# A change to a kernel

A Trainium2 kernel in raw Bass. Each change is traced through the code before it is run; then its result is given, and at the end why.

## The inputs

From the reference program:

~~~python
D_MODEL = 1024
BATCH = 1
SEQ = 2048
DEPTH = 1
DEC_BATCH = 8
DEC_SEQ = 8
PAST_LEN = 2048
PAGE_SIZE = 128
CONV_DIM = 1024
CONV_WIDTH = 3
N_HEADS = 8
N_KV_HEADS = 2
HEAD_DIM = 128
ATT_DIM = N_HEADS * HEAD_DIM
N_IDX_HEADS = 8
IDX_DIM = 64
TOPK_MAX = 256
Q_BLOCK = 128
EPS = 1e-6
NEG_INF = -1e30
kernel_name = "gated_conv_dsa_parallel_hybrid_step"
_drawn_inputs = setup_inputs
def setup_inputs(seed: int = 0) -> dict:
    key = jax.random.key(seed)
    ks = jax.random.split(key, 24)
    f32 = jnp.float32
    n_pages = PAST_LEN // PAGE_SIZE
    n_used = DEC_BATCH * n_pages
    n_phys = n_used + max(1, n_used // 4)
    p_cols = int(sum(_proj_sizes()))
    page_table = jax.random.permutation(ks[0], n_phys)[:n_used].reshape(DEC_BATCH, n_pages).astype(jnp.int32)
    nrm = lambda k, shape, s: jax.random.normal(k, shape, f32) * s
    return {
        "x_prompt": nrm(ks[1], (BATCH, SEQ, D_MODEL), 1.0),
        "x_sample": nrm(ks[2], (DEC_BATCH, DEC_SEQ, D_MODEL), 1.0),
        "c_prompt": nrm(ks[3], (BATCH, D_MODEL), 1.0),
        "c_sample": nrm(ks[4], (DEC_BATCH, D_MODEL), 1.0),
        "cache_k": nrm(ks[5], (DEPTH, n_phys, PAGE_SIZE, N_KV_HEADS, HEAD_DIM), 1.0),
        "cache_v": nrm(ks[6], (DEPTH, n_phys, PAGE_SIZE, N_KV_HEADS, HEAD_DIM), 1.0),
        "cache_kidx": nrm(ks[7], (DEPTH, n_phys, PAGE_SIZE, IDX_DIM), 1.0),
        "state_conv": nrm(ks[8], (DEPTH, DEC_BATCH, CONV_WIDTH - 1, CONV_DIM), 1.0),
        "page_table": page_table,
        "norm_g": 1.0 + nrm(ks[9], (DEPTH, D_MODEL), 0.05),
        "w_mod": nrm(ks[10], (DEPTH, D_MODEL, 3 * D_MODEL), 0.5 * D_MODEL ** -0.5),
        "b_mod": nrm(ks[11], (DEPTH, 3 * D_MODEL), 0.02),
        "w_in": nrm(ks[12], (DEPTH, D_MODEL, p_cols), D_MODEL ** -0.5),
        "conv_w": nrm(ks[13], (DEPTH, CONV_WIDTH, CONV_DIM), CONV_WIDTH ** -0.5),
        "q_norm": 1.0 + nrm(ks[14], (DEPTH, HEAD_DIM), 0.05),
        "k_norm": 1.0 + nrm(ks[15], (DEPTH, HEAD_DIM), 0.05),
        "w_proj_a": nrm(ks[16], (DEPTH, CONV_DIM, D_MODEL), CONV_DIM ** -0.5),
        "w_proj_b": nrm(ks[17], (DEPTH, ATT_DIM, D_MODEL), ATT_DIM ** -0.5),
        "w_out": nrm(ks[18], (DEPTH, D_MODEL, D_MODEL), D_MODEL ** -0.5),
    }
def setup_inputs(seed=0):
    import zlib
    import numpy as np
    out = dict(_drawn_inputs(seed))
    spreads = {}
    factors = {'cache_k': 6.474, 'cache_v': 5.188, 'cache_kidx': 5.534, 'q_norm': 8.0}
    for name, (base, spread) in spreads.items():
        noise = np.random.default_rng([zlib.crc32(name.encode()), seed]).standard_normal(out[name].shape)
        drawn = base * np.exp(spread * noise) if base else spread * noise
        out[name] = __import__('jax').numpy.asarray(drawn.astype(out[name].dtype))
    for name, factor in factors.items():
        out[name] = (out[name] * factor).astype(out[name].dtype)
    return out
~~~

## The kernel

This version passes the check below. Parts that the changes do not touch are left out, as marked.

~~~python
from contextlib import ExitStack
import numpy as np
import concourse.bass as bass
from concourse import mybir
F32, F32R = mybir.dt.float32, mybir.dt.float32r
BF16, F16 = mybir.dt.bfloat16, mybir.dt.float16
U32, I32 = mybir.dt.uint32, mybir.dt.int32
ALU = mybir.AluOpType
ACT = mybir.ActivationFunctionType
AX_X = mybir.AxisListType.X
P = 128
D = 1024
SEQ = 2048
NSEQ, NNEW = 8, 8
# ... lines 15 to 19 left out
HEADS, KV, HD = 8, 2, 128
IH, ID = 8, 64
# ... lines 22 to 24 left out
TILE = 512
TILES = SEQ // TILE
BLOCKS = TILE // P
KC = D // P
NS = NSEQ * NNEW
# ... lines 30 to 32 left out
SIZES = [("uh", 1024), ("ub", 1024), ("uc", 1024), ("za", 1024), ("q", 1024), ("k", 256), ("v", 256),
         ("qi", 512), ("ki", 64), ("wi", 8), ("zb", 1024), ("ga", 1024), ("gb", 1024)]
OFFSET = {}
_at = 0
# ... lines 37 to 44 stand in the diff
OUT_B = [("pb", f) for f in range(KC)]
OUT_Y = [("wo", f) for f in range(KC)]
GEMMS = [(t, n, f) for t in range(TILES) for n, f in PROJ_A + PROJ_B + OUT_B + OUT_Y]
WEIGHTS = len(GEMMS) // TILES
def parts(t):
    return ("P", "S") if t == 0 else ("P",)
PRODUCTS = [(j, p) for j, (t, n, f) in enumerate(GEMMS) for p in parts(t)]
PBANK = {jp: i % 4 for i, jp in enumerate(PRODUCTS)}
# ... lines 53 to 55 left out
    def mark(self, *event):
        self.n += self.by
        self.values[event] = self.n
        return self.sem, self.by
    def at(self, *event):
        return self.sem, self.values[event] if self.known else 1
    def end(self):
        return self.sem, max(self.values.values(), default=1)
def program(nc, ins, outs, plan):
    known = bool(plan)
    ctx = ExitStack()
    def signal(name, by=1):
        return Signal(ctx.enter_context(nc.semaphore(name)), plan.setdefault(name, {}), known, by)
    banks = plan.setdefault("banks", {})
    def bank(*key):
        return banks[key] if known else 4
# ... lines 72 to 74 left out
        at = cursor[0]
# ... lines 76 to 78 left out
    def at(name, shape, dt, offset):
        return nc.alloc_sbuf_tensor_at(name, shape, dt, offset=offset)
    def own(name, shape, dt=F32):
        size = int(np.prod(shape[1:])) * (2 if dt in (BF16, F16) else 4)
        return at(name, shape, dt, region(size))
    rKT, rV, rKH, rKL = region(16384), region(16384), region(8192), region(8192)
    rH, rW, rB, rM, rS = region(32768), region(24576), region(32768), region(16384), region(32768)
    KT = at("KT", [P, KV, SEQ], F32, rKT)
    V = at("V", [P, SEQ // P, KV * HD], F32, rV)
    KIH = at("KIH", [P, SEQ], F32R, rKH)
    KIL = at("KIL", [P, SEQ], F32R, rKL)
    HTH = at("HTH", [P, KC, TILE], F32R, rH)
    HTL = at("HTL", [P, KC, TILE], F32R, rH + 16384)
    LP = at("LP", [P, 2, 2, SEQ], F32, rH)
    BBH = at("BBH", [P, KC, TILE], F32R, rH)
    BBL = at("BBL", [P, KC, TILE], F32R, rH + 16384)
# ... lines 95 to 97 left out
    XN = at("XN", [P, BLOCKS, D], F32, rB)
    SQ = [at(f"SQ{i}", [P, TILE], F32, rB + 2048 * i) for i in range(2)]
    RS = [at(f"RS{i}", [P, TILE], F32, rB + 2048 * (2 + i)) for i in range(2)]
# ... lines 101 to 107 stand in the diff
    GB = at("GB", [P, KC, TILE], F32, rB + 16384)
    KLOW = at("KLOW", [P, KV, SEQ], F32R, rKT)
    KHIGH = at("KHIGH", [P, KV, SEQ], F32R, rB + 16384)
    XR = [at(f"XR{i}", [P, BLOCKS, P], F32, rB + 16384 + 2048 * i) for i in range(2)]
    YO = [at(f"YO{i}", [P, BLOCKS, P], F32, rB + 20480 + 2048 * i) for i in range(2)]
    QI = at("QI", [P, IH, TILE], F32R, rM)
    BB = at("BB", [P, HEADS, TILE], F32, rM)
    SC = at("SC", [P, BLOCKS, SEQ], F32, rS)
    MGH = at("MGH", [P, KC, TILE], F32R, rS)
    MGL = at("MGL", [P, KC, TILE], F32R, rS + 16384)
    MW = [at(f"MW{i}", [P, KC, P], F32, rS + 4096 * i) for i in range(8)]
    U = own("U", [P, TILE + 2])
    rT = region(5 * 2048)
    T = [at(f"T{i}", [P, TILE], F32, rT + 2048 * i) for i in range(5)]
# ... lines 122 to 130 left out
    BD = own("BD", [P, TILE], F16)
    ident = own("ident", [P, P])
    ones = own("ones", [P, P])
    COL = own("COL", [P, 58])
# ... lines 135 to 140 stand in the diff
    MROW = [PFX, T[1]]
    def small(a, n):
        return SMALL[:, a:a + n]
    SS, SV, RT, R1, R2 = small(0, 4), small(4, 4), small(8, 4), small(12, 4), small(16, 4)
    EPSC = small(20, 1)
    LO, HI, MID, CNT, NEED, ABS = (small(24 + 6 * i, 5) for i in range(6))
    PM = small(60, 16).rearrange("p (u h c) -> p u h c", u=2, h=2)
# ... lines 148 to 168 left out
    sT = [at(f"sT{i}", [P, NS], F32, rV + 7168 + 256 * i) for i in range(5)]
    sU = at("sU", [P, NSEQ, NNEW + 2], F32, rV + 8448)
    sYT = [at(f"sYT{i}", [P, NS], F32, rV + 8832 + 256 * i) for i in range(2)]
    sKO = at("sKO", [NS, KV * HD], F32, rV + 9344)
    sKIO = at("sKIO", [NS, ID], F32, rV + 10368)
    sQT = at("sQT", [P, NS], F32, rV + 10624)
# ... lines 175 to 178 left out
    sRS = [at(f"sRS{i}", [P, NS], F32, rV + 13696 + 256 * i) for i in range(2)]
    sAS = at("sAS", [P, 8, NS], F32, rV + 14208)
# ... lines 181 to 211 left out
    ps = [ctx.enter_context(nc.psum_tensor(f"ps{i}", [P, TILE], F32)) for i in range(8)]
# ... lines 213 to 217 left out
        signal(n) for n in ("biased", "conv_t", "conv_store", "constants_v", "xs_mod"))
# ... lines 219 to 242 left out
    q_out = [signal(f"q_out{i}", 16) for i in range(2)]
    ma_out = [signal(f"ma_out{i}", 16) for i in range(2)]
    y_out = [signal(f"y_out{i}", 16) for i in range(2)]
    k_out, ki_out, v_out, s_out = (signal(n, 16) for n in ("k_out", "ki_out", "v_out", "s_out"))
# ... lines 247 to 251 left out
    x_t, x_mod, h_high, h_ready = (signal(n) for n in ("x_t", "x_mod", "h_high", "h_ready"))
    w_high, w_split = signal("w_high"), signal("w_split")
    product, evac = signal("product"), signal("evac")
# ... lines 255 to 260 stand in the diff
    u_ready, taps, conv, ba_high, ba_ready, gate_mul = (
        signal(n) for n in ("u_ready", "taps", "conv", "ba_high", "ba_ready", "gate_mul"))
    qk, logits, row_max, expd, diag, p_t, p_copy, p_copy_a, pv, rb, rb_copy, attn, attn_z = (
        signal(n) for n in ("qk", "logits", "row_max", "expd", "diag", "p_t", "p_copy", "p_copy_a", "pv", "rb",
                            "rb_copy", "attn", "attn_z"))
# ... lines 266 to 273 left out
        signal(n) for n in ("s_bx_copy", "s_kt", "s_kt_act", "s_kt_dve", "s_qk", "s_row_max", "s_exp", "s_pt",
                            "s_pt_copy", "s_scaled", "s_pv", "s_turned", "s_attn", "s_attn_z"))
# ... lines 276 to 280 left out
    def width(i):
        return (i + 1) * P
    def pieces(w):
        return [(c, min(TILE, w - c)) for c in range(0, w, TILE)]
# ... lines 285 to 292 left out
    UNITS = [(b, pr) for b in range(BLOCKS) for pr in range(HEADS // 2)]
# ... lines 294 to 300 left out
        before = p_use(t, u, c) - 3
        if before >= 0 and PT_USES[before][0] == t:
            engine.wait_ge(*pv.at(*PT_USES[before]))
    scores = lambda t: SC0 if t == 0 else SC
# ... lines 305 to 311 stand in the diff
    @block.sync
    def _(sp):
        def load_w(j):
            if j >= len(GEMMS):
                return
            if j >= 3:
                sp.wait_ge(*product.at(j - 3, last_part(GEMMS[j - 3][0])))
# ... lines 319 to 348 left out
        for a, n, src in ((0, 8, row("norm_g")), (8, 24, row("b_mod")),
                          (32, 24, ins["conv_w"][0].rearrange("w (k p) -> (w k) p", p=P)),
                          (56, 1, ins["q_norm"]), (57, 1, ins["k_norm"])):
# ... lines 352 to 367 left out
        def store_a(t, i):
            n, f = PROJ_A[i]
            r = slice(t * TILE, (t + 1) * TILE)
            if n == "ki":
                sp.wait_ge(*a_done.at(t, i, "P"))
                sp.dma_start(outs["kidx_prompt"][0, 0, r].rearrange("(b p) d -> p b d", p=P), KIO[:, :, :]
                             ).then_inc(*ki_out.mark(t))
            if n == "k":
                sp.wait_ge(*a_done.at(t, i, "P"))
                sp.dma_start(outs["k_prompt"][0, 0, r, f].rearrange("(b p) d -> p b d", p=P), KO[:, :, :]
                             ).then_inc(*k_out.mark(t, f))
            if n == "v":
                sp.wait_ge(*a_done.at(t, i, "P"))
# ... lines 381 to 387 stand in the diff
                name, src = ("k_sample", sKO) if n == "k" else ("v_sample", sV)
                sp.dma_start(outs[name][0].rearrange("s t h d -> (s t) (h d)"), src[:, :]).then_inc(*s_out.mark(n))
            if t == 0 and n == "ki":
                sp.wait_ge(*a_done.at(t, i, "S"))
                sp.dma_start(outs["kidx_sample"][0].rearrange("s t d -> (s t) d"), sKIO[:, :]).then_inc(*s_out.mark(n))
        def load_q(t, u):
            b, pr = UNITS[u]
            if u >= 2:
                sp.wait_ge(*qk.at(t, u - 2))
            elif u == 0:
# ... lines 398 to 400 left out
                sp.wait_ge(*q_out[0].at(t, 6))
                sp.wait_ge(*q_out[1].at(t, 7))
# ... lines 403 to 412 left out
        for t in range(TILES):
            first = t * (len(GEMMS) // TILES)
            if t == 0:
                store_w(0)
                store_w(1)
# ... lines 418 to 424 stand in the diff
            for i in range(len(PROJ_B)):
                j = first + len(PROJ_A) + i
                if j + 3 not in AFTER_PAGES:
# ... lines 428 to 434 left out
                if n == "pa":
                    sp.wait_ge(*gate_mul.at(t, f, "P"))
                    sp.dma_start(ma_scratch[t, f], T[3 + f % 2][:, :]).then_inc(*ma_out[f % 2].mark(t, f))
                n, f = GEMMS[j - 1][1:]
                if n == "gb":
                    sp.wait_ge(*evac.at(j - 1, "P"))
# ... lines 441 to 494 left out
    def _(act):
# ... lines 496 to 504 left out
        def norm(t):
# ... lines 506 to 513 left out
            for p in parts(t):
                v, r, n = (SV, RT, P) if p == "P" else (NEED[:, 1:2], NEED[:, 2:3], NS)
                act.wait_ge(*var.at(t, p))
                act.activation(r[0:n], v[0:n], ACT.Sqrt).then_inc(*root_x.mark(t, p))
        def modulate(t):
            if t == 0:
                act.wait_ge(*mod_ready.at("AM"))
            for k in range(KC):
# ... lines 522 to 526 left out
                act.activation(T[3 + k % 2][:, :], ps[bank("x_t", t, k)][:, :], ACT.Identity,
                               bias=MOD[:, k, 0:1], scale=AM[:, k, 0:1]).then_inc(*x_mod.mark(t, k))
        def parts_out(t, j):
            if t == 0:
                act.wait_ge(*s_parts.at(j))
                act.activation(sRAW[:, :, :].rearrange("p l c -> p (l c)"), ps[bank("parts", j)][:, 0:2 * P], ACT.Copy
                               ).then_inc(*s_parts_copy.mark(j))
# ... lines 534 to 582 stand in the diff
                for w in (2, 1, 0):
                    if w == 0:
                        if f:
                            act.wait_ge(*ba_ready.at(t, f - 1, p))
                    if p == "P":
                        src, dst = U[:, w:w + TILE], (T[0], T[2], T[1])[w][:, :]
                    else:
                        src, dst = sU[:, :, w:w + NNEW], s3((sT[0], sT[2], sT[1])[w][:, :])
                    ins_ = act.activation(dst, src, ACT.Copy, scale=COL[:, 32 + 8 * w + f:33 + 8 * w + f])
                ins_.then_inc(*taps.mark(t, f, p))
        def branch_high(f):
            for p in parts(t):
                act.wait_ge(*conv.at(t, f, p))
                if f == 0 and p == "P":
                    act.wait_ge(*q_out[0].at(t, HEADS - 2))
                    act.wait_ge(*q_out[1].at(t, HEADS - 1))
# ... lines 599 to 605 left out
        def evac_b(t, i, j):
            n, f = PROJ_B[i]
            for p in parts(t):
# ... lines 609 to 613 left out
                if n == "uh":
# ... lines 615 to 618 left out
                    dst = tt[1][:, :]
                elif n == "uc":
                    dst = tt[2][:, :]
                elif n == "ub":
                    dst = tt[3][:, :]
                elif n == "za":
                    dst, func = tt[4][:, :], ACT.Silu
                elif n == "ga":
# ... lines 627 to 630 left out
                    dst, func = tt[1 + f % 2][:, :], ACT.Sigmoid
                elif n == "pa":
                    if f >= 2 and p == "P":
                        act.wait_ge(*ma_out[f % 2].at(t, f - 2))
                    dst = tt[3 + f % 2][:, :]
                elif n == "zb":
                    dst, func = (SZB if p == "P" else sSZB)[:, f, :], ACT.Silu
                else:
                    dst, func = (GB if p == "P" else sGB)[:, f, :], ACT.Sigmoid
# ... lines 640 to 775 left out
        def evac_c(t, n, f, j):
            for p in parts(t):
# ... lines 778 to 780 left out
                if n == "pb":
                    if f >= 2:
                        act.wait_ge(*mg_ready.at(t, f - 2, p))
                    act.activation((T if p == "P" else sT)[3 + f % 2][:, :], src, ACT.Copy).then_inc(*evac.mark(j, p))
                elif p == "P":
                    if f >= 2:
                        act.wait_ge(*y_t.at(t, f - 2, p))
                    act.activation(T[1 + f % 2][:, :], src, ACT.Copy, scale=MOD[:, 16 + f, 0:1]).then_inc(*evac.mark(j, p))
                else:
                    if f >= 2:
                        act.wait_ge(*y_t.at(t, f - 2, p))
                    act.activation(sYT[f % 2][:, :], src, ACT.Copy).then_inc(*evac.mark(j, p))
# ... lines 793 to 796 left out
        for t in range(TILES):
            j = len(GEMMS) // TILES * t
# ... lines 799 to 810 stand in the diff
                if t and i == len(PROJ_B) - 1:
                    query_high(t, 0)
# ... lines 813 to 862 left out
    def _(pe):
        freed = {}
# ... lines 865 to 869 left out
        def aux(*key):
            b = 4 + count[0] % around[0]
            count[0] += 1
            banks[key] = b
            claim(b)
            return b
        def mm(out, lhsT, rhs, start=True, stop=True, **more):
            return pe.matmul(out, lhsT, rhs, start=start, stop=stop, **more)
        def turn(out, in_):
            n = in_.shape[0]
            a = in_.base_partition() if callable(in_.base_partition) else in_.base_partition
            return pe.transpose(out, in_, ident[a:a + n, a:a + n])
# ... lines 882 to 911 left out
        freed[4] = prep_c.at("rows")
        freed[5] = prep_c.at("c")
        freed[6] = prep_c.at("state")
        freed[7] = mod_ready.at("AM")
        def turn_x(t):
            pe.wait_ge(*xnorm.at(t, last_part(t)))
# ... lines 918 to 923 left out
            if t == 0:
                b = aux("x_t", t, "S")
                for k in range(KC):
                    ins_ = turn(ps[b][:, k * NS:(k + 1) * NS], sXN[:, k * P:(k + 1) * P])
                ins_.then_inc(*x_t.mark(t, "S"))
# ... lines 929 to 935 stand in the diff
                operand = {"pa": sBA, "pb": sBB2, "wo": sMG}.get(n, sHT)
                b = aux("parts", j)
                for k in range(KC):
                    if (n, f) == PROJ_A[0]:
                        pe.wait_ge(*h_ready.at(t, "S"))
                    elif f == 0 and n in ("pa", "pb", "wo"):
                        pe.wait_ge(*operand_ready(t, n, k, "S"))
                    ins_ = mm(ps[b][:, 0:2 * P], operand[:, k, :], WLH[j % 3][:, :, k, :], k == 0, k == KC - 1)
                ins_.then_inc(*s_parts.mark(j))
                freed[b] = s_parts_copy.at(j)
            hi, lo = {"pa": (BAH, BAL), "pb": (BBH, BBL), "wo": (MGH, MGL)}.get(n, (HTH, HTL))
            b = PBANK[j, "P"]
            claim(b)
            for k in range(KC):
                if (n, f) == PROJ_A[0]:
                    pe.wait_ge(*h_ready.at(t, k, "P"))
                elif f == 0 and n in ("pa", "pb", "wo"):
                    pe.wait_ge(*operand_ready(t, n, k, "P"))
                out = ps[b][:, :]
# ... lines 955 to 961 stand in the diff
                b = PBANK[j, "S"]
                claim(b)
                mm(ps[b][:, 0:NS], sRAW[:, 0, :], PAIR[:, :]).then_inc(*product.mark(j, "S"))
                freed[b] = evac.at(j, "S")
        def after_a(t, i, j):
# ... lines 967 to 978 stand in the diff
                    b = aux("aux", t, i, p)
                    for blk in range(blocks):
                        ins_ = turn(ps[b][0:rows, blk * P:(blk + 1) * P], src[:, blk * rows:(blk + 1) * rows])
                    ins_.then_inc(*aux_done.mark(t, i, p))
                    freed[b] = a_done.at(t, i, p)
                elif n == "ki":
# ... lines 985 to 987 left out
                    if p == "P":
                        for blk in range(BLOCKS):
                            ins_ = turn(ps[b][:, 256 + 8 * blk:264 + 8 * blk], src[ID:ID + IH, blk * P:(blk + 1) * P])
                        ins_.then_inc(*aux_done.mark(t, i, p))
                        freed[b] = a_done.at(t, i, p)
                    else:
                        pe.wait_ge(*w8_ready.at(t, p))
                        b2 = aux("w_rows", t)
                        for h in range(IH):
                            ins_ = mm(ps[b2][:, h * NS:(h + 1) * NS], ident[0:IH, h:h + 1].to_broadcast([IH, P]), sW8[:, 0:NS])
                        ins_.then_inc(*aux_done.mark(t, i, p))
                        freed[b] = a_done.at(t, i, p)
# ... lines 1000 to 1005 stand in the diff
                pe.wait_ge(*kt_ready.at(t, f, p))
                b = aux("kT", t, f, p)
                blocks, rows = (BLOCKS, P) if p == "P" else (1, NS)
                for blk in range(blocks):
                    src = KT[:, f, t * TILE + blk * P:t * TILE + (blk + 1) * P] if p == "P" else sKT[:, f, :]
# ... lines 1011 to 1028 stand in the diff
                sample_logits(s, c)
            for s, c in sample_groups(i):
                pe.wait_ge(*kx_dup.at(s))
# ... lines 1032 to 1036 left out
            if i == SAMPLE_ITEMS:
                b = aux("snew")
                mm(ps[b][:, :], sKIH[:, :], sQI[:, :, :].rearrange("p h t -> p (h t)"), True, False)
                mm(ps[b][:, :], sKIL[:, :], sQI[:, :, :].rearrange("p h t -> p (h t)"), False, True).then_inc(*s_idx.mark("new"))
# ... lines 1041 to 1161 left out
        def head_logits(t, u):
            blk, pr = UNITS[u]
# ... lines 1164 to 1182 left out
        def head_values(t, u):
            blk, pr = UNITS[u]
# ... lines 1185 to 1206 left out
        def turn_y(t, f, j):
            for p in parts(t):
                b = aux("y", t, f, p)
                if p == "P":
                    pe.wait_ge(*evac.at(j, p))
# ... lines 1212 to 1221 left out
        turn_modulation(4)
        turn_modulation(5)
        freed[3] = mod_ready.at("gate")
# ... lines 1225 to 1238 stand in the diff
                    sample_index(i)
                    if i == SAMPLE_ITEMS + 2:
                        around[0] = 3
# ... lines 1242 to 1270 left out
    def _(dve):
# ... lines 1272 to 1329 left out
        def modulate(t):
            for k in range(KC):
                dve.wait_ge(*x_mod.at(t, k))
                if t and k == 0:
                    dve.wait_ge(*product.at(len(GEMMS) // TILES * t - KC - 1, last_part(t - 1)))
                dve.tensor_copy(HTH[:, k, :], T[3 + k % 2][:, :]).then_inc(*h_high.mark(t, k, "P"))
            if t == 0:
                dve.wait_ge(*x_t.at(t, "S"))
# ... lines 1338 to 1341 left out
                dve.tensor_tensor(tmp, tmp, bc(MOD[:, 0:8, :]), ALU.add).then_inc(*xs_mod.mark())
                dve.wait_ge(*xs_mod.at())
                dve.tensor_copy(sHTH[:, :, :], T[0][:, :].rearrange("p (k t) -> p k t", k=KC)).then_inc(*h_high.mark(t, "S"))
        def item_a(t, i, j):
            n, f = PROJ_A[i]
            for p in parts(t):
# ... lines 1348 to 1354 stand in the diff
                    cols = [slice(t * TILE, (t + 1) * TILE)] if prompt else [slice(0, NS), slice(NS, 2 * NS)]
                    if not prompt:
                        dve.tensor_copy(sW8[:, :], src[ID:ID + IH, :]).then_inc(*w8_ready.mark(t, p))
# ... lines 1358 to 1362 left out
                    dve.wait_ge(*aux_done.at(t, i, p))
# ... lines 1364 to 1370 left out
                    else:
                        dve.tensor_copy(sKIO[:, :], ps[b][0:NS, 0:ID])
                        ins_ = dve.tensor_scalar(sWR[:, :, :, :].rearrange("p s h t -> p h s t"),
# ... lines 1374 to 1405 stand in the diff
                elif n == "v":
                    dve.wait_ge(*aux_done.at(t, i, p))
                    b = bank("aux", t, i, p)
                    if prompt:
                        ins_ = dve.tensor_copy(V[:, BLOCKS * t:BLOCKS * (t + 1), f * HD:(f + 1) * HD],
                                               ps[b][:, :].rearrange("p (b d) -> p b d", b=BLOCKS))
                    else:
                        ins_ = dve.tensor_copy(sV[:, f * HD:(f + 1) * HD], ps[b][0:NS, 0:HD])
# ... lines 1414 to 1421 stand in the diff
                    for e in range(2):
                        half = slice(e * ID, (e + 1) * ID)
# ... lines 1424 to 1446 stand in the diff
                dve.wait_ge(*s_idx.at(s, c))
                rl = PFX[:, 4 * NS * (n % 2):4 * NS * (n % 2 + 1)]
                link(dve.scalar_tensor_tensor(
                    rl.rearrange("p (g x) -> p g x", g=4), ps[bank("sidx", s, c)][:, 0:4 * NS].rearrange("p (g x) -> p g x", g=4), 0.0,
                    sWR[:, s, :, :].rearrange("p h t -> p (h t)").unsqueeze(1).to_broadcast([P, 4, NS]), ALU.max, ALU.mult))
                dve.tensor_reduce(sST[:, 4 * c:4 * c + 4, s * NNEW:(s + 1) * NNEW],
                                  rl.rearrange("p (g h t) -> p g t h", g=4, h=IH), AX_X, ALU.add).then_inc(*s_sum.mark(s, c))
# ... lines 1454 to 1513 left out
        def choose(t, row, n, c, name, r):
            hi, lo, need = HI[0:n, c:c + 1], LO[0:n, c:c + 1], NEED[0:n, c:c + 1]
            runs = pieces(row.shape[1])
# ... lines 1517 to 1530 left out
        def sample_attention():
# ... lines 1532 to 1550 left out
            def scale(u):
# ... lines 1552 to 1580 left out
        def mask_logits(t, u):
            blk, pr = UNITS[u]
            runs = pieces(width(BLOCKS * t + blk))
            if u >= 2:
                dve.wait_ge(*pv.at(t, u - 2))
            if pr == 0:
                dve.wait_ge(*(biased if blk in index_blocks(t) else causal).at(t, blk))
            for hh in range(2):
# ... lines 1589 to 1596 stand in the diff
                                  ).then_inc(*row_max.mark(t, u, hh))
        def finish(t, u):
            blk, pr = UNITS[u]
# ... lines 1600 to 1603 left out
        def attend(t):
            dve.wait_ge(*gate_mul.at(t, KC - 1, "P"))
            dve.wait_ge(*product.at(len(GEMMS) // TILES * t + len(PROJ_A) + len(PROJ_B) - 1, last_part(t)))
# ... lines 1607 to 1635 left out
            dve.tensor_tensor(BBL[:, k, :], BB[:, k, :], BBH[:, k, :].bitcast(F32), ALU.subtract).then_inc(*bb_low_dve.mark(t, k, "P"))
# ... lines 1637 to 1646 left out
                link(dve.tensor_tensor(x, x, T[1 + f % 2][:, :] if p == "P" else sMA[:, f, :], ALU.add))
                dve.tensor_copy((MGH if p == "P" else sMGH)[:, f, :], x).then_inc(*merged.mark(t, f, p))
# ... lines 1649 to 1680 left out
        dve.tensor_tensor(MOD[:, 16:24, :], ps[3][:, 144:216].rearrange("p (f c) -> p f c", c=9),
                          COL[:, 24:32].unsqueeze(2).to_broadcast([P, 8, 9]), ALU.add).then_inc(*mod_ready.mark("gate"))
# ... lines 1683 to 1691 stand in the diff
            if t == 0:
                sample_attention()
# ... lines 1694 to 1712 left out
    def _(pool):
# ... lines 1714 to 1777 left out
                pool.wait_ge(dve_step.sem, abs_values[t, "S"] if known else 1)
# ... lines 1779 to 1820 left out
                pool.tensor_tensor(x if p == "P" else sMA[:, f, :], x, g, ALU.mult).then_inc(*gate_mul.mark(t, f, p))
# ... lines 1822 to 1836 left out
        def attn_gate(t, u):
            blk, pr = UNITS[u]
# ... lines 1839 to 1843 left out
            pool.tensor_tensor(sBBL, sBB[:, :, :], sBBH.bitcast(F32), ALU.subtract).then_inc(*bb_low_pool.mark(t, 0, "S"))
# ... lines 1845 to 1848 left out
            pool.tensor_tensor(BBL[:, k, :], BB[:, k, :], BBH[:, k, :].bitcast(F32), ALU.subtract).then_inc(*bb_low_pool.mark(t, k, "P"))
        def merge_low(t, f):
            for p in parts(t):
                pool.wait_ge(*merged.at(t, f, p))
                x = (T if p == "P" else sT)[3 + f % 2][:, :]
                hi, lo = (MGH, MGL) if p == "P" else (sMGH, sMGL)
# ... lines 1855 to 1953 left out
~~~

## The check

Each version is built for the chip and then run in the instruction-level simulator with its race detector on. The run must end, and the outputs must be finite and agree with the reference within bounds. A version can fail by a data race, a semaphore race, a deadlock, NaN or inf, wrong values, a read of memory that it has not written, or a refusal by the build. The simulator fills memory that was never written with NaN and refuses most reads of bytes that still belong to an earlier tile.

## Change 1, to the kernel above

~~~diff
--- before.py
+++ after.py
@@ -37,8 +37,8 @@
 for _name, _size in SIZES:
     OFFSET[_name] = _at
     _at += _size
-PROJ_A = [("ki", 0)] + [("k", h) for h in range(KV)] + [("v", h) for h in range(KV)] \
-    + [("q", h) for h in range(HEADS)] + [("qi", i) for i in range(IH // 2)]
+PROJ_A = [("ki", 0)] + [("qi", i) for i in range(IH // 2)] + [("q", h) for h in range(HEADS)] \
+    + [("k", h) for h in range(KV)] + [("v", h) for h in range(KV)]
 PROJ_B = [(n, f) for f in range(KC) for n in ("uh", "uc", "ub", "za")] \
     + [(n, f) for f in range(KC) for n in ("ga", "pa")] \
     + [("gb", f) for f in range(KC)] + [("zb", f) for f in range(KC)]
@@ -101,7 +101,8 @@
     QO = [at(f"QO{i}", [P, TILE], F32, rB + 2048 * (4 + i)) for i in range(2)]
     KO = at("KO", [P, BLOCKS, P], F32, rB + 2048 * 6)
     KIO = at("KIO", [P, BLOCKS, ID], F32, rB + 2048 * 7)
-    AS = at("AS", [P, 8, TILE], F32, rB + 16384)
+    AS = at("AS", [P, 4, TILE], F32, rB + 16384)
+    QSQ = [at(f"QSQ{i}", [P, TILE], F32, rB + 24576 + 2048 * i) for i in range(4)]
     BAH = at("BAH", [P, KC, TILE], F32R, rB)
     BAL = at("BAL", [P, KC, TILE], F32R, rB + 16384)
     SZB = at("SZB", [P, KC, TILE], F32, rB)
@@ -135,6 +136,7 @@
     MOD = own("MOD", [P, 24, 9])
     AM = own("AM", [P, KC, 9])
     WI = own("WI", [P, BLOCKS, IH])
+    RQ = own("RQ", [P, BLOCKS, HEADS])
     HALO = own("HALO", [P, KC, 2])
     SMALL = own("SMALL", [P, 96])
     PFX = own("PFX", [P, TILE])
@@ -255,6 +257,7 @@
     s_parts, s_parts_copy, s_parts_sum = signal("s_parts"), signal("s_parts_copy"), signal("s_parts_sum")
     aux_done, root, kt_ready, w8_ready, a_done = (
         signal(n) for n in ("aux_done", "root", "kt_ready", "w8_ready", "a_done"))
+    quad_root, quad_turned, quad_done = signal("quad_root"), signal("quad_turned"), signal("quad_done")
     idx_done, relu, scored, causal, mask = (signal(n) for n in ("idx_done", "relu", "scored", "causal", "mask"))
     kx_t, kx_high, kx_split, s_idx, s_sum, s_score_t = (
         signal(n) for n in ("kx_t", "kx_high", "kx_split", "s_idx", "s_sum", "s_score_t"))
@@ -305,7 +308,17 @@
     late_blocks = lambda t: (2, 3) if t == TILES - 1 else ()
     late_runs = lambda t, u: [(b, r) for b in late_blocks(t) for r in range(4) if u == 4 * (b - 2) + r]
     index_blocks = lambda t: [b for b in range(BLOCKS) if width(BLOCKS * t + b) > TOPK]
-    NORMED = [i for i, (n, f) in enumerate(PROJ_A) if n in ("k", "q")]
+    NORMED = {"P": [i for i, (n, f) in enumerate(PROJ_A) if n == "k"],
+              "S": [i for i, (n, f) in enumerate(PROJ_A) if n in ("k", "q")]}
+    STAGED = {"P": [i for i, (n, f) in enumerate(PROJ_A) if n != "q"], "S": list(range(len(PROJ_A)))}
+    STAGES = {"P": 4, "S": 8}
+    stage = lambda i, p: (AS if p == "P" else sAS)[:, STAGED[p].index(i) % STAGES[p], :]
+    quads = lambda i: [PROJ_A[i][1] // 4] if PROJ_A[i][0] == "q" and PROJ_A[i][1] % 4 == 3 else []
+    SHARES = [{"q": 10, "k": 5, "v": 9}.get(n, 0) for n, f in PROJ_A]
+    def index_share(t, i):
+        units = [(b, h, c, n) for b in index_blocks(t) for h in range(IH) for c, n in pieces(width(BLOCKS * t + b))]
+        m = len(units)
+        return units[m * sum(SHARES[:i]) // sum(SHARES):m * sum(SHARES[:i + 1]) // sum(SHARES)]
     s3 = lambda ap: ap.rearrange("p (s t) -> p s t", s=NSEQ)
     last_part = lambda t: parts(t)[-1]
     block = ctx.enter_context(nc.Block())
@@ -381,7 +394,7 @@
                 sp.dma_start(outs["v_prompt"][0, 0, r, f].rearrange("(b p) d -> p b d", p=P),
                              V[:, BLOCKS * t:BLOCKS * (t + 1), f * HD:(f + 1) * HD]).then_inc(*v_out.mark(t, f))
             if n == "q":
-                sp.wait_ge(*a_done.at(t, i, "P"))
+                sp.wait_ge(*evac.at(t * WEIGHTS + i, "P"))
                 sp.dma_start(q_scratch[t, :, f], QO[f % 2][:, :]).then_inc(*q_out[f % 2].mark(t, f))
             if t == 0 and n in ("k", "v") and f == 1:
                 sp.wait_ge(*a_done.at(t, i, "S"))
@@ -418,7 +431,9 @@
             for i in range(len(PROJ_A)):
                 load_w(first + i + 3)
                 store_w(first + i + 2)
-                if i >= 3:
+                if i and PROJ_A[i - 1][0] == "q":
+                    store_a(t, i - 1)
+                if i >= 3 and PROJ_A[i - 3][0] != "q":
                     store_a(t, i - 3)
             for i in range(len(PROJ_A) - 3, len(PROJ_A)):
                 store_a(t, i)
@@ -534,49 +549,57 @@
         def evac_a(t, i, j):
             n, f = PROJ_A[i]
             for p in parts(t):
-                m = TILE if p == "P" else NS
-                dst = (AS if p == "P" else sAS)[:, i % 8, :]
                 act.wait_ge(*product.at(j, p))
-                if i >= 8:
-                    act.wait_ge(*a_done.at(t, i - 8, p))
-                elif t and i == 0:
+                if t and i == 0:
                     for f_ in range(2):
                         act.wait_ge(*y_out[f_].at(t - 1, KC - 2 + f_))
-                src = ps[PBANK[j, p]][:, 0:m]
-                if i in NORMED:
-                    act.activation(dst, src, ACT.Copy)
-                    q = NORMED.index(i)
+                src = ps[PBANK[j, p]][:, 0:TILE if p == "P" else NS]
+                if n == "q" and p == "P":
+                    if t or f >= 2:
+                        act.wait_ge(*(q_out[f % 2].at(t, f - 2) if f >= 2 else q_out[f % 2].at(t - 1, HEADS - 2 + f)))
+                    act.activation(QO[f % 2][:, :], src, ACT.Copy, scale=COL[:, 56:57])
+                    if f >= 4:
+                        act.wait_ge(*aux_done.at(t, "quad", f // 4 - 1))
+                    act.activation(QSQ[f % 4][:, :], src, ACT.Square).then_inc(*evac.mark(j, p))
+                    continue
+                at_ = STAGED[p].index(i)
+                if at_ >= STAGES[p]:
+                    act.wait_ge(*a_done.at(t, STAGED[p][at_ - STAGES[p]], p))
+                if i in NORMED[p]:
+                    act.activation(stage(i, p), src, ACT.Copy)
+                    q = NORMED[p].index(i)
                     if q >= 2:
-                        act.wait_ge(*aux_done.at(t, NORMED[q - 2], p))
+                        act.wait_ge(*aux_done.at(t, NORMED[p][q - 2], p))
                     sq = (SQ if p == "P" else sSQ)[q % 2][:, :]
                     act.activation(sq, src, ACT.Square).then_inc(*evac.mark(j, p))
                 else:
-                    act.activation(dst, src, ACT.Copy).then_inc(*evac.mark(j, p))
+                    act.activation(stage(i, p), src, ACT.Copy).then_inc(*evac.mark(j, p))
         def root_a(t, i):
-            if i not in NORMED:
-                return
-            q = NORMED.index(i)
             for p in parts(t):
+                if i not in NORMED[p]:
+                    continue
+                q = NORMED[p].index(i)
                 act.wait_ge(*aux_done.at(t, i, p))
                 if q >= 2:
-                    act.wait_ge(*a_done.at(t, NORMED[q - 2], p))
+                    act.wait_ge(*a_done.at(t, NORMED[p][q - 2], p))
                 m = TILE if p == "P" else NS
                 rs = (RS if p == "P" else sRS)[q % 2][:, :]
                 act.activation(rs, ps[bank("aux", t, i, p)][:, 0:m], ACT.Sqrt, bias=EPSC, scale=1.0 / HD
                                ).then_inc(*root.mark(t, i, p))
+            for g in quads(i):
+                act.wait_ge(*aux_done.at(t, "quad", g))
+                act.activation(RS[g][:, :], ps[bank("quad", t, g)][:, :], ACT.Sqrt, bias=EPSC, scale=1.0 / HD
+                               ).then_inc(*quad_root.mark(t, g))
         relus = [0]
-        def index_relu(t):
-            act.wait_ge(*a_done.at(t, len(PROJ_A) - 1, last_part(t)))
-            for b in index_blocks(t):
-                for h in range(IH):
-                    for c, n in pieces(width(BLOCKS * t + b)):
-                        r = relus[0]
-                        relus[0] += 1
-                        act.wait_ge(*idx_done.at(t, b, h, c))
-                        if r >= 4:
-                            act.wait_ge(*scored.at(r - 4))
-                        act.activation(T[1 + r % 4][:, 0:n], ps[bank("idx", t, b, h, c)][:, 0:n], ACT.Relu
-                                       ).then_inc(*relu.mark(r))
+        def index_relu(t, i):
+            for b, h, c, n in index_share(t, i):
+                r = relus[0]
+                relus[0] += 1
+                act.wait_ge(*idx_done.at(t, b, h, c))
+                if r >= 4:
+                    act.wait_ge(*scored.at(r - 4))
+                act.activation(T[1 + r % 4][:, 0:n], ps[bank("idx", t, b, h, c)][:, 0:n], ACT.Relu
+                               ).then_inc(*relu.mark(r))
         def conv_taps(f):
             for p in parts(t):
                 act.wait_ge(*u_ready.at(t, f, p))
@@ -799,12 +822,12 @@
             for i in range(len(PROJ_A)):
                 parts_out(t, j)
                 split_high(j + 2)
+                index_relu(t, i)
                 evac_a(t, i, j)
                 if i:
                     root_a(t, i - 1)
                 j += 1
             root_a(t, len(PROJ_A) - 1)
-            index_relu(t)
             if t == 0:
                 duplicate(0)
             for i in range(len(PROJ_B)):
@@ -929,7 +952,7 @@
                 freed[b] = xs_mod.at()
         def operand_ready(t, n, k, p):
             return bb_ready_at(t, k, p) if n == "pb" else {"pa": ba_ready, "wo": mg_ready}[n].at(t, k, p)
-        def products(j):
+        def products(j, between=()):
             t, n, f = GEMMS[j]
             pe.wait_ge(*(w_split.at(j) if t == 0 else w_in_[j % 3].at(j)))
             if t == 0:
@@ -955,7 +978,10 @@
                 mm(out, WH[j % 3][:, k, :], hi[:, k, :], k == 0, False)
                 mm(out, WH[j % 3][:, k, :], lo[:, k, :], False, False)
                 ins_ = mm(out, WL[j % 3][:, k, :], hi[:, k, :], False, k == KC - 1)
-            ins_.then_inc(*product.mark(j, "P"))
+                if k == KC - 1:
+                    ins_.then_inc(*product.mark(j, "P"))
+                for unit in between[len(between) * k // KC:len(between) * (k + 1) // KC]:
+                    score(t, *unit)
             freed[b] = evac.at(j, "P")
             if t == 0:
                 pe.wait_ge(*s_parts_sum.at(j))
@@ -967,12 +993,21 @@
             n, f = PROJ_A[i]
             for p in parts(t):
                 m, blocks = (TILE, BLOCKS) if p == "P" else (NS, 1)
-                src = (AS if p == "P" else sAS)[:, i % 8, :]
                 rows = m // blocks
+                if n == "q" and p == "P":
+                    for g in quads(i):
+                        pe.wait_ge(*evac.at(j, p))
+                        b = aux("quad", t, g)
+                        for x in range(4):
+                            ins_ = mm(ps[b][32 * x:32 * x + 32, :], ones[:, 0:32], QSQ[x][:, :])
+                        ins_.then_inc(*aux_done.mark(t, "quad", g))
+                        freed[b] = quad_root.at(t, g)
+                    continue
+                src = stage(i, p)
                 pe.wait_ge(*evac.at(j, p))
-                if i in NORMED:
+                if i in NORMED[p]:
                     b = aux("aux", t, i, p)
-                    q = NORMED.index(i)
+                    q = NORMED[p].index(i)
                     mm(ps[b][:, 0:m], ones[:, :], (SQ if p == "P" else sSQ)[q % 2][:, :]).then_inc(*aux_done.mark(t, i, p))
                     freed[b] = root.at(t, i, p)
                 elif n == "v":
@@ -1000,6 +1035,13 @@
                         freed[b2] = a_done.at(t, i, p)
         def turn_keys(t, i):
             n, f = PROJ_A[i]
+            for g in quads(i):
+                pe.wait_ge(*quad_root.at(t, g))
+                b = aux("quad_t", t, g)
+                for blk in range(BLOCKS):
+                    ins_ = turn(ps[b][:, blk * P:(blk + 1) * P], RS[g][:, blk * P:(blk + 1) * P])
+                ins_.then_inc(*quad_turned.mark(t, g))
+                freed[b] = quad_done.at(t, g)
             if n != "k":
                 return
             for p in parts(t):
@@ -1011,18 +1053,15 @@
                     ins_ = turn(ps[b][0:rows, blk * P:(blk + 1) * P], src)
                 ins_.then_inc(*aux_done.mark(t, "kT", f, p))
                 freed[b] = a_done.at(t, i, p)
-        def index(t):
-            for blk in index_blocks(t):
-                for h in range(IH):
-                    if h % 2 == 0:
-                        pe.wait_ge(*a_done.at(t, PROJ_A.index(("qi", h // 2)), "P"))
-                    for c, n in pieces(width(BLOCKS * t + blk)):
-                        b = aux("idx", t, blk, h, c)
-                        q = QI[:, h, blk * P:(blk + 1) * P]
-                        mm(ps[b][:, 0:n], q, KIH[:, c:c + n], True, False)
-                        mm(ps[b][:, 0:n], q, KIL[:, c:c + n], False, True).then_inc(*idx_done.mark(t, blk, h, c))
-                        freed[b] = relu.at(relus[0])
-                        relus[0] += 1
+        def score(t, blk, h, c, n):
+            if c == 0:
+                pe.wait_ge(*a_done.at(t, PROJ_A.index(("qi", h // 2)), "P"))
+            b = aux("idx", t, blk, h, c)
+            q = QI[:, h, blk * P:(blk + 1) * P]
+            mm(ps[b][:, 0:n], q, KIH[:, c:c + n], True, False)
+            mm(ps[b][:, 0:n], q, KIL[:, c:c + n], False, True).then_inc(*idx_done.mark(t, blk, h, c))
+            freed[b] = relu.at(relus[0])
+            relus[0] += 1
         relus = [0]
         def sample_index(i):
             for s, c in sample_groups(i - 1):
@@ -1225,14 +1264,13 @@
         for t in range(TILES):
             j = len(GEMMS) // TILES * t
             for i in range(len(PROJ_A)):
-                products(j)
+                products(j, index_share(t, i))
                 if i:
                     after_a(t, i - 1, j - 1)
                 if i >= 2:
                     turn_keys(t, i - 2)
                 j += 1
             after_a(t, len(PROJ_A) - 1, j - 1)
-            index(t)
             for i in range(len(PROJ_B)):
                 products(j)
                 if t == 0:
@@ -1348,7 +1386,9 @@
                 prompt = p == "P"
                 m, blocks = (TILE, BLOCKS) if prompt else (NS, 1)
                 rows = m // blocks
-                src = (AS if prompt else sAS)[:, i % 8, :]
+                if n == "q" and prompt:
+                    continue
+                src = stage(i, p)
                 if n == "ki":
                     dve.wait_ge(*evac.at(j, p))
                     hi, lo = (KIH, KIL) if prompt else (sKIH, sKIL)
@@ -1374,32 +1414,18 @@
                                                  ps[bank("w_rows", t)][:, :].rearrange("p (h s t) -> p h s t", h=IH, s=NSEQ),
                                                  float(np.float32(float(IH) ** -0.5)) * float(ID) ** -0.5, None, ALU.mult)
                     ins_.then_inc(*a_done.mark(t, i, p))
-                elif i in NORMED:
+                elif i in NORMED[p]:
                     dve.wait_ge(*root.at(t, i, p))
-                    rs = (RS if prompt else sRS)[NORMED.index(i) % 2][:, :]
+                    rs = (RS if prompt else sRS)[NORMED[p].index(i) % 2][:, :]
                     link(dve.reciprocal(rs, rs))
                     col = COL[:, 57:58] if n == "k" else COL[:, 56:57]
                     if n == "k":
                         dst = KT[:, f, t * TILE:(t + 1) * TILE] if prompt else sKT[:, f, :]
                     else:
-                        if prompt and (t or f >= 2):
-                            dve.wait_ge(*(q_out[f % 2].at(t, f - 2) if f >= 2 else q_out[f % 2].at(t - 1, HEADS - 2 + f)))
-                        dst = QO[f % 2][:, :] if prompt else sQT[:, :]
+                        dst = sQT[:, :]
                     ins_ = dve.scalar_tensor_tensor(dst, src, col, rs, ALU.mult, ALU.mult)
                     if n == "k":
                         ins_.then_inc(*kt_ready.mark(t, f, p))
-                        dve.wait_ge(*aux_done.at(t, "kT", f, p))
-                        b = bank("kT", t, f, p)
-                        if prompt:
-                            if f:
-                                dve.wait_ge(*k_out.at(t, f - 1))
-                            elif t:
-                                dve.wait_ge(*k_out.at(t - 1, 1))
-                            dve.tensor_copy(KO[:, :, :].rearrange("p b d -> p (b d)"), ps[b][:, :]).then_inc(*a_done.mark(t, i, p))
-                        else:
-                            dve.tensor_copy(sKO[:, f * HD:(f + 1) * HD], ps[b][0:NS, 0:HD]).then_inc(*a_done.mark(t, i, p))
-                    elif prompt:
-                        ins_.then_inc(*a_done.mark(t, i, p))
                     else:
                         link(ins_)
                         dve.tensor_copy(sQ[:, :, f, :], s3(sQT[:, :])).then_inc(*a_done.mark(t, i, p))
@@ -1414,8 +1440,10 @@
                     ins_.then_inc(*a_done.mark(t, i, p))
                 else:
                     dve.wait_ge(*evac.at(j, p))
-                    hi = (T[1] if prompt else sT[1])[:, 0:m]
+                    hi = (T[0] if prompt else sT[1])[:, 0:m]
                     q = QI if prompt else sQI
+                    if t == 1 and f == 0:
+                        dve.wait_ge(*s_out.at("conv"))
                     if f:
                         dve.wait_ge(*a_done.at(t, i - 1, p))
                     link(dve.tensor_copy(hi.bitcast(F32R), src))
@@ -1424,23 +1452,40 @@
                         dve.tensor_copy(q[0:ID, 2 * f + e, :], src[half])
                         ins_ = dve.tensor_tensor(q[ID:2 * ID, 2 * f + e, :], src[half], hi[half], ALU.subtract)
                     ins_.then_inc(*a_done.mark(t, i, p))
+        def turned_a(t, i):
+            n, f = PROJ_A[i]
+            for g in quads(i):
+                dve.wait_ge(*quad_turned.at(t, g))
+                dve.reciprocal(RQ[:, :, 4 * g:4 * g + 4],
+                               ps[bank("quad_t", t, g)][:, :].rearrange("p (b x r) -> p b x r", b=BLOCKS, x=4)[:, :, :, 0]
+                               ).then_inc(*quad_done.mark(t, g))
+            if n != "k":
+                return
+            for p in parts(t):
+                dve.wait_ge(*aux_done.at(t, "kT", f, p))
+                b = bank("kT", t, f, p)
+                if p == "P":
+                    if f:
+                        dve.wait_ge(*k_out.at(t, f - 1))
+                    elif t:
+                        dve.wait_ge(*k_out.at(t - 1, 1))
+                    dve.tensor_copy(KO[:, :, :].rearrange("p b d -> p (b d)"), ps[b][:, :]).then_inc(*a_done.mark(t, i, p))
+                else:
+                    dve.tensor_copy(sKO[:, f * HD:(f + 1) * HD], ps[b][0:NS, 0:HD]).then_inc(*a_done.mark(t, i, p))
         relus = [0]
-        def weigh(t):
-            for blk in index_blocks(t):
-                runs = pieces(width(BLOCKS * t + blk))
-                for h in range(IH):
-                    for c, n in runs:
-                        r = relus[0]
-                        relus[0] += 1
-                        dve.wait_ge(*relu.at(r))
-                        dst = scores(t)[:, blk, c:c + n]
-                        x = T[1 + r % 4][:, 0:n]
-                        w = WI[:, blk, h:h + 1]
-                        if h == 0:
-                            dve.tensor_scalar(dst, x, w, None, ALU.mult).then_inc(*scored.mark(r))
-                        else:
-                            dve.wait_ge(*scored.at(r - len(runs)))
-                            dve.scalar_tensor_tensor(dst, x, w, dst, ALU.mult, ALU.add).then_inc(*scored.mark(r))
+        def weigh(t, i):
+            for blk, h, c, n in index_share(t, i):
+                r = relus[0]
+                relus[0] += 1
+                dve.wait_ge(*relu.at(r))
+                dst = scores(t)[:, blk, c:c + n]
+                x = T[1 + r % 4][:, 0:n]
+                w = WI[:, blk, h:h + 1]
+                if h == 0:
+                    dve.tensor_scalar(dst, x, w, None, ALU.mult).then_inc(*scored.mark(r))
+                else:
+                    dve.wait_ge(*scored.at(r - len(pieces(width(BLOCKS * t + blk)))))
+                    dve.scalar_tensor_tensor(dst, x, w, dst, ALU.mult, ALU.add).then_inc(*scored.mark(r))
         def sample_index():
             def weigh_pages(s, c):
                 n = 4 * s + c
@@ -1589,8 +1634,8 @@
                 for x, (c, n) in enumerate(runs):
                     dve.wait_ge(*qk.at(t, u, hh, c))
                     ins_ = dve.tensor_tensor_reduce(LP[:, u % 2, hh, c:c + n], ps[bank("qk", t, u, hh, c)][:, 0:n],
-                                                    scores(t)[:, blk, c:c + n], 1.0, -3e38, ALU.add, ALU.max,
-                                                    PM[:, u % 2, hh, x:x + 1])
+                                                    scores(t)[:, blk, c:c + n], RQ[:, blk, 2 * pr + hh:2 * pr + hh + 1],
+                                                    -3e38, ALU.add, ALU.max, PM[:, u % 2, hh, x:x + 1])
                     ins_.then_inc(*logits.mark(t, u, hh, c))
                 dve.wait_ge(*logits.at(t, u, hh, runs[-1][0]))
                 dve.tensor_reduce(NM[:, u % 2, hh:hh + 1], PM[:, u % 2, hh, 0:len(runs)], AX_X, ALU.max, negate=True
@@ -1683,9 +1728,13 @@
         for t in range(TILES):
             j = len(GEMMS) // TILES * t
             for i in range(len(PROJ_A)):
-                item_a(t, i, j)
+                weigh(t, i)
+                if i:
+                    item_a(t, i - 1, j - 1)
+                if i >= 2:
+                    turned_a(t, i - 2)
                 j += 1
-            weigh(t)
+            item_a(t, len(PROJ_A) - 1, j - 1)
             if t == 0:
                 sample_index()
             select(t)
~~~

### Trace

1. Hunks in order.
- PROJ_A becomes ki 0, qi 1-4, q 5-12, k 13-14, v 15-16.
- AS shrinks to 4 stages; QSQ[0..3] take rB+24576..32768.
- RQ [P,4,8] is added (128 bytes).
- Semaphores quad_root, quad_turned and quad_done are added.
- NORMED and STAGED are split by part; `index_share` is added.
- SP stores q after `evac`, one item late.
- ACT writes QO and QSQ; relus are spread; the wait on the last a_done is removed.
- PE runs `score` between product steps, plus quad sums and turns.
- DVE uses T[0] for qi, gains `turned_a` and spreads `weigh`; the logits take RQ as scalar.

2. Staging. For P, STAGED is [0,1,2,3,4,13,14,15,16]. Item 4 uses stage 0 and waits a_done(0); 13 uses stage 1 and waits a_done(1); 16 uses stage 0 and waits a_done(4). QSQ ends at 24576+8192=32768, the end of rB. AS ends at 24576. They do not overlap. XR, YO and GB of tile t-1 are earlier users, and the y_out waits at `t and i == 0` come before the stage writes.

3. Who still needs a_done for a P query? It is no longer marked. `root_a` asks only through NORMED["P"]=[13,14]; `store_a` asks evac; `evac_a` asks only through STAGED. The printed lines hold no other such wait.

4. QO. ACT writes QO[f%2], then QSQ with evac on the second activation. ScalarE's queue is strict FIFO, and the older AS/SQ pair has the same form. Reuse waits on q_out f-2, or on heads 6 and 7 of t-1. At f=2 (i=7), head 0's store is issued in SP iteration 6 after product(6). Product 7 is not needed for that, so there is no cycle.

5. QSQ reuse. f=4 is i=9 and waits aux_done("quad",0). PE issues it in after_a(8), iteration 9, behind products(9). The share inside products(9) needs index_relu(9), which ACT runs before evac_a(9), and weigh(9), which DVE runs first in iteration 9. S product 9 needs parts_out(9), also earlier on ACT. The chain is acyclic. Tile t+1 heads 0-3 follow the y_out wait.

6. Quad arithmetic. Four matmuls with ones[:,0:32] write partitions 32x..32x+31 of one bank, 512 columns. As the Trainium skill's PSUM page says, first_mm clears the bank only on the quadrants written, so the four starts do not wipe each other. Column tiles at 0, 32, 64 and 96 are named positions in its TensorE page. After Sqrt and the block transposes, column 128b+32x+r holds the root for head 4g+x; `[:, :, :, 0]` picks p,b,x. It is stored at RQ[:, b, 4g+x]. The logits read RQ[:, blk, 2*pr+hh], so all eight heads match.

7. Is the new scalar right? The old form was qk and bias with a factor of 1.0, then max. The new one multiplies by 1/rms. QO already carries q_norm, so the product equals the normalised logit. RQ is a [P,1] fp32 operand; the Trainium skill permits a per-partition scalar on VectorE. Whether this builder call takes one there is not printed. RQ is written in `turned_a` at items 8 and 12, long before attention.

8. RS sharing. RS[0] holds quad 0 from ACT iteration 9 and is turned in PE iteration 10. Key 13 overwrites it in ACT iteration 14 after aux_done(13), which PE issues after the turn. Quad 1 is turned in iteration 14; key 14 overwrites RS[1] in iteration 15 after aux_done(14). PE matmuls complete in program order, so both close.

9. Shares. The SHARES sum is 80+10+18=108. At t=0, with blocks 2 and 3, there are 16 units: item 5 gets 0..1, item 13 starts at 11, item 16 gets 14..16. The last bound is m, so none is lost. PE, ACT and DVE call the same function in the same order, and the relus counters agree. Item 5 is the first that can hold a unit; qi 3 finishes with DVE iteration 5, and `if c == 0` waits its a_done. DVE's weigh(5) comes before item_a(4), though: does that block? Unit 0 has h=0 and needs only qi item 1. At t=3, with blocks 12-15, runs are 4 each, m=128; item 5's share is 128*10//108=11 units, so h reaches 2 and needs qi item 2, done in DVE iteration 3. At t=1, blocks 4-7 have 2 runs, m=64, share 5, h up to 2; at t=2, 3 runs, m=96, share 8, h up to 2. At item 6, item_a(4) is done, so any h is safe.

10. Other cycles. PE iteration i claims, among others, banks used in iteration i-1 and freed by root(i-2), quad_done(i-3) or a_done of kT(i-3), all made by iteration i-1 work. DVE turned_a(14) in iteration 16 waits k_out(t,0). SP issues that at i=16 after product(16); on DVE, product(16) needs nothing later than weigh(16), which runs before that wait. Then turned_a(14) marks, and SP's tail store proceeds. The last turn is 16-2=14, so both keys are covered.

11. The removed a_done wait. Did it guard T[0] or RS against later ACT writes? PE waits kt_ready(t,1) in iteration 16, after DVE's qi work and its RS read; ACT waits PROJ_B products that follow. That orders conv taps and BAH. T[1..4] relus wait scored(r-4), and qi now uses T[0], so no mixing remains. The next user's wait on the last scored units lies in left-out lines, and that access also existed before.

12. QI at t=1. The added `s_out.at("conv")` orders a sample store before the DVE overwrite. s_out is one semaphore shared by several stores, and the skill's DMA page warns that increments in flight can fill a count. Whether later s_out stores can be in flight with conv is in left-out lines, so it remains open.

13. SC0 and setup buffers. SC0's address is left out, and its writes now happen earlier, during items 5-16. SC at t>=1 replaces MGH only after idx_done, behind the wo products. QI is written earlier, but BB's readers precede pb. V and KT writes move later.

14. Product interleaving. The score matmuls use banks 4-7 and products banks 0-3, so the open groups do not share a zero region. The product increment stays on its last matmul.

15. Weighing. Every cycle traced closes, and the head mapping is exact. The riskiest new access is ACT's QSQ/QO overwrite, closed by `aux_done.at(t, "quad", ...)` and q_out. What remains includes the shared s_out count and SC0's unseen placement. The forecast is a pass, with the semaphore as the leading alternative.

Verdict before the run: it passes the check (chance of passing: 70 in 100).

### Result

The version passed the check. It also gave the right result on a Trainium2 chip.

## Why change 1 passed

A near version deadlocked:

~~~text
DeadlockException: Deadlock detected!
simulate(): machine quiescent with 27 timeline(s) still parked — deadlock:
  core 0 I-2208: parked on SemWait { wait: SyncWait { sync_type: semaphore, id: 150, ant_name: Some("q_out0"), wait_mode: sem_ge_imm, wait_value: Some(16), wait_reg: None }, receive_overhead_ns: 8 }
  core 0 I-25847: parked on SemWait { wait: SyncWait { sync_type: semaphore, id: 187, ant_name: Some("root"), wait_mode: sem_ge_imm, wait_value: Some(2), wait_reg: None }, receive_overhead_ns: 7 }
[cut]
~~~

From that version to this one:

~~~diff
--- before.py
+++ after.py
@@ -432,5 +432,7 @@
                 load_w(first + i + 3)
                 store_w(first + i + 2)
-                if i >= 3:
+                if i and PROJ_A[i - 1][0] == "q":
+                    store_a(t, i - 1)
+                if i >= 3 and PROJ_A[i - 3][0] != "q":
                     store_a(t, i - 3)
             for i in range(len(PROJ_A) - 3, len(PROJ_A)):
~~~

The most fragile place is ACT's new wait on its own query stores. At t=0, `evac_a` of item 7 (head 2) waits `q_out[0]` for head 0, item 5.

SP iteration i first runs `load_w(first + i + 3)`, which waits product(i), of part S at t=0. In the near version `store_a(t, i - 3)` sends head 0 only in iteration 8, after product(8).

The S product of item 8 needs the parts sum. That needs `parts_out` of item 8 on ACT, which stands behind the blocked `evac_a` of item 7, so the cycle closes.

The message fits. `q_out0` waiting for 16 is its first store. `root` waiting for 2 is likely DVE on item 6, part S: `root_a(t, i - 1)` for item 6 follows `evac_a` of item 7, and only item 5's S root has been marked.

`if i and PROJ_A[i - 1][0] == "q":` sends head 0 in iteration 6, after product(6), whose ACT work precedes item 7. In general head f-2 leaves in iteration f+4, before item f+5 needs it. The rule comes from the code: a store must not sit behind a product that its own waiter has to enable with work queued behind the wait.

The trace in hindsight. The forecast was right. Step 4 decided it: head 0's store goes out in SP iteration 6 after product(6), and item 7 is not needed for it. It leaves out that the S product of item 6 needs `parts_out`, though step 5 states that link for item 9.

The shares recount to 16, 64, 96 and 128 units, with 1, 5, 8 and 11 in item 5.

Steps 11, 12 and 13 rested on left-out lines: the next users of T, the later `s_out` stores, and SC0's address. Step 7 left open whether the builder takes a per-partition scalar. The build settles that operand, and the simulator pass settles the others for the checker. The correct chip output supports them but proves no ordering.

To carry over. When a compute engine starts to wait on a DMA store of its own staging buffer, list what the issuing queue waits for before that store, and check that none of it needs work queued behind the waiter. Include the extra sample-part steps of the first tile.
